# A change to a kernel

A Trainium2 kernel in Tile. Each change is traced through the code before it is run; then its result is given, and at the end why.

## The inputs

From the reference program:

~~~python
D_MODEL = 1024
BATCH = 1
SEQ = 512
DEPTH = 1
MLA_HEADS = 4
QK_NOPE_DIM = 64
QK_ROPE_DIM = 32
V_HEAD_DIM = 64
Q_RANK = D_MODEL // 4
KV_RANK = D_MODEL // 8
ROPE_BASE = 10000.0
Q_BLOCK = 128
SG_GROUPS = 4
SG_WIDTH = D_MODEL // 4
SG_CHUNK = 128
CONV_WIDTH = D_MODEL // 4
CONV_K = 3
POOL_WINDOWS = (2, 4, 8, 16)
POOL_WIDTH = D_MODEL // 4
POOL_GROUP = POOL_WIDTH // 4
N_BRANCH = 4
D_FF = 4 * D_MODEL
EPS = 1e-6
N_IN = Q_RANK + KV_RANK + QK_ROPE_DIM + 2 * SG_WIDTH + 3 * CONV_WIDTH + POOL_WIDTH + N_BRANCH * D_MODEL
kernel_name = 'hybrid_gated_mla_sgmlp_conv_pool_block'
_first_inputs = setup_inputs
_narrow_inputs = setup_inputs
~~~

The reference program's inputs, by name, type and shape:

~~~text
x: float32 [1, 512, 1024]
positions: int32 [1, 512]
norm_mix_pre: float32 [1, 1024]
w_in: float32 [1, 1024, 6048]
gate_b: float32 [1, 4096]
q_norm: float32 [1, 256]
w_uq: float32 [1, 256, 384]
kv_norm: float32 [1, 128]
w_ukv: float32 [1, 128, 512]
w_br_mla: float32 [1, 256, 1024]
sg_ln_g: float32 [1, 256]
sg_ln_b: float32 [1, 256]
sg_w: float32 [1, 4, 128, 128]
sg_b: float32 [1, 4, 128]
w_br_sg: float32 [1, 256, 1024]
conv_w: float32 [1, 3, 256]
w_br_conv: float32 [1, 256, 1024]
pool_w: float32 [1, 4, 64, 64]
pool_scale: float32 [1, 256]
w_br_pool: float32 [1, 256, 1024]
w_out: float32 [1, 1024, 1024]
norm_mix_post: float32 [1, 1024]
norm_ffn_pre: float32 [1, 1024]
w_ff1: float32 [1, 1024, 4096]
w_ff2: float32 [1, 4096, 1024]
norm_ffn_post: float32 [1, 1024]
~~~

## The kernel

This version passes the check below.

~~~python
import math
from contextlib import ExitStack
import numpy as np
import concourse.bass as bass
import concourse.tile as tile
from concourse import mybir
from concourse.masks import make_identity
F32 = mybir.dt.float32
F32R = mybir.dt.float32r
I32 = mybir.dt.int32
AF = mybir.ActivationFunctionType
ALU = mybir.AluOpType
AX = mybir.AxisListType
PSUM = bass.MemoryType.PSUM
P = 128
S = 512
NT = S // P
D = 1024
KD = D // P
H = 4
DN, DR, DV = 64, 32, 64
DQ = DN + DR
QR, KVR = 256, 128
NA = QR + KVR + DR
SGW = 256
DFF = 4096
NFF = DFF // P
EPS = 1e-6
WINDOWS = (2, 4, 8, 16)
WARM = 8
TWO_PI = 2.0 * math.pi
def _pieces(v, bits):
    out = []
    for b in bits:
        if b is None or v == 0.0:
            out.append(float(np.float32(v)))
            v = 0.0
            continue
        m, e = math.frexp(v)
        c = math.ldexp(round(math.ldexp(m, b)), e - b)
        out.append(c)
        v -= c
    return out
def _centred(v):
    return v - TWO_PI * round(v / TWO_PI)
_C0 = dict(gpre=KD, invf=16)
_C1 = dict(gateb=32, qn=2, kvn=1, convw=6, pscale=2, invw=2, invc=32, sgb=256, lng=256, lnb=256, sgw=512)
def _cols(spec):
    at, o = {}, 0
    for k, n in spec.items():
        at[k] = (o, o + n)
        o += n
    return at, o
C0, NC0 = _cols(_C0)
C1, NC1 = _cols(_C1)
def build(ctx, tc, d, out):
    nc = tc.nc
    DVE, POOL = nc.vector, nc.gpsimd
    class InOrder:
        def __init__(self, engine, on):
            self.engine, self.on = engine, on
        def __getattr__(self, name):
            op = getattr(self.engine, name)
            def issue(*a, **k):
                ins = op(*a, **k)
                if self.on:
                    tc.keep_in_program_order(ins)
                return ins
            return issue
    PE, ACT = InOrder(nc.tensor, True), InOrder(nc.scalar, False)
    def f(t):
        return t.bitcast(F32)
    const = ctx.enter_context(tc.tile_pool(name="const", bufs=1))
    wp = ctx.enter_context(tc.tile_pool(name="wp", bufs=1))
    def load(src, n=1024):
        raw = wp.tile([P, 1024], F32, tag="raw", name="raw", bufs=3)
        nc.sync.dma_start(raw[:, :n], src)
        return raw
    def split_w(raw, n=1024):
        hi = wp.tile([P, 1024], F32R, tag="wh", name="wh", bufs=5)
        lo = wp.tile([P, 1024], F32R, tag="wl", name="wl", bufs=5)
        ACT.copy(hi[:, :n], raw[:, :n])
        DVE.tensor_tensor(lo[:, :n], raw[:, :n], f(hi)[:, :n], ALU.subtract)
        return hi, lo
    def weights(src, n=1024):
        return split_w(load(src, n), n)
    def mm3(ps, lhs, rhs, start, stop):
        PE.matmul(ps, lhs[0], rhs[0], start=start, stop=False)
        PE.matmul(ps, lhs[0], rhs[1], start=False, stop=False)
        PE.matmul(ps, lhs[1], rhs[0], start=False, stop=stop)
    def sl(pair, *ix):
        return pair[0][ix], pair[1][ix]
    def rsqrt(dst, src, n):
        POOL.tensor_tensor(dst, src, nhalf[:, :n], ALU.pow)
    c0 = const.tile([P, NC0], F32, name="c0")
    c1 = const.tile([P, NC1], F32, name="c1")
    pos = const.tile([P, NT], I32, name="pos")
    POOL.dma_start(pos, d["pos"])
    ident = const.tile([P, P], F32, name="ident")
    make_identity(nc, ident)
    ones = const.tile([P, P], F32, name="ones")
    POOL.memset(ones, 1.0)
    nhalf = const.tile([P, 8], F32, name="nhalf")
    POOL.memset(nhalf, -0.5)
    warm = const.tile([P, P], F32, name="warm")
    DVE.memset(warm, 0.0)
    act0 = const.tile([P, 1], F32, name="act0")
    ACT.copy(act0, warm[:, :1])
    mask = const.tile([P, P], F32, name="mask")
    POOL.memset(mask, 0.0)
    POOL.affine_select(out=mask, in_=mask, compare_op=ALU.is_ge, fill=-3.0e38, base=0,
                       pattern=[[-1, P]], channel_multiplier=1)
    def k0(n):
        return c0[:, C0[n][0]:C0[n][1]]
    def k1(n):
        return c1[:, C1[n][0]:C1[n][1]]
    s1 = ctx.enter_context(ExitStack())
    zp = s1.enter_context(tc.tile_pool(name="zp", bufs=1))
    outs = s1.enter_context(tc.tile_pool(name="outs", bufs=1))
    gp = s1.enter_context(tc.tile_pool(name="gp", bufs=1))
    mm = ctx.enter_context(tc.tile_pool(name="mm", bufs=8, space=PSUM))
    def bank(name):
        return mm.tile([P, 512], F32, tag="mm", name=name)
    ps = bank("warm")
    for _ in range(WARM):
        PE.matmul(ps[:, :P], warm, warm, start=True, stop=True)
    zh = zp.tile([P, KD, S], F32R, name="zh")
    zl = zp.tile([P, KD, S], F32R, name="zl")
    z = (zh, zl)
    rbc = zp.tile([P, S], F32, name="rbc")
    rx = zp.tile([P, NT], F32, name="rx")
    cs = zp.tile([P, 2, NT, 16], F32, name="cs")
    def halves(name):
        return [outs.tile([P, 2, S], F32R, name=f"{name}{c}") for c in "hl"]
    aT, bT, cT, dT = halves("a"), halves("b"), halves("c"), halves("d")
    s2 = ExitStack()
    st = s2.enter_context(tc.tile_pool(name="st", bufs=1, reuse_waits="tile"))
    groups = ((0, 1), (1, 2), (2, 4), (4, 6), (6, 8))
    xts, was = [], []
    for a, b in groups:
        xt = st.tile([P, 2, S], F32, tag="xT", name="xT", bufs=4)
        if a == 0:
            nc.sync.dma_start(xt[:, 0, :S // 2], d["xT"][:, 0, :S // 2])
            nc.sync.dma_start(c0, d["c0"])
        else:
            nc.sync.dma_start(xt[:, :b - a, :], d["xT"][:, a:b, :])
        xts.append(xt)
        wa = st.tile([P, 2, NA], F32, tag="wA", name="wA", bufs=3)
        nc.sync.dma_start(wa[:, :b - a, :], d["wA"][:, a:b, :])
        was.append(wa)
        if a == 0:
            nc.sync.dma_start(xt[:, 0, S // 2:], d["xT"][:, 0, S // 2:])
    wv = [load(d["wV"][i]) for i in range(2)]
    wah = st.tile([P, KD, NA], F32R, name="wah")
    wal = st.tile([P, KD, NA], F32R, name="wal")
    cos, sin = cs[:, 0], cs[:, 1]
    def rope_tables():
        n2, n1 = 2.0 ** 22, 2.0 ** 11
        c_a, c_b, c_c = _pieces(TWO_PI, (12, 12, None))
        ph = _pieces(_centred(n2), (11, 11, None))
        th = _pieces(_centred(n1), (11, 11, None))
        def small(name, dt=F32):
            return st.tile([P, NT, 16], dt, name=name)
        posf = st.tile([P, NT], F32, name="posf")
        DVE.tensor_copy(posf, pos)
        ang, ii = small("ang"), small("ii", I32)
        kn, km, kk_, sres, lres = small("kn"), small("km"), small("kk"), small("sres"), small("lres")
        DVE.tensor_tensor(ang, posf.unsqueeze(2).broadcast_to([P, NT, 16]),
                          k0("invf").unsqueeze(1).broadcast_to([P, NT, 16]), ALU.mult)
        def rint(dst, src, scale):
            DVE.tensor_scalar(ii, src, scale, None, ALU.mult)
            DVE.tensor_copy(dst, ii)
        def fma(dst, a, c, b):
            DVE.scalar_tensor_tensor(dst, a, c, b, ALU.mult, ALU.add)
        rint(kn, ang, 1.0 / n2)
        fma(ang, kn, -n2, ang)
        rint(km, ang, 1.0 / n1)
        fma(lres, km, -n1, ang)
        DVE.tensor_scalar(sres, km, th[0], None, ALU.mult)
        fma(sres, kn, ph[0], sres)
        rint(kk_, sres, 1.0 / TWO_PI)
        fma(sres, kk_, -c_a, sres)
        fma(sres, kk_, -c_b, sres)
        fma(sres, km, th[1], sres)
        fma(sres, kn, ph[1], sres)
        fma(sres, kk_, -c_c, sres)
        fma(sres, km, th[2], sres)
        fma(sres, kn, ph[2], sres)
        rint(kk_, lres, 1.0 / TWO_PI)
        fma(lres, kk_, -c_a, lres)
        fma(lres, kk_, -c_b, lres)
        fma(lres, kk_, -c_c, lres)
        DVE.tensor_tensor(sres, sres, lres, ALU.add)
        rint(kk_, sres, 1.0 / TWO_PI)
        fma(sres, kk_, -c_a, sres)
        fma(sres, kk_, -c_b, sres)
        fma(sres, kk_, -c_c, sres)
        top = 3.1415925
        DVE.tensor_scalar(sres, sres, top, -top, ALU.min, ALU.max)
        DVE.scalar_tensor_tensor(lres, sres, -1.0, sres, ALU.mult, ALU.max)
        DVE.tensor_scalar(lres, lres, -1.0, 0.5 * math.pi, ALU.mult, ALU.add)
        return lres, sres
    psA = [bank("psA") for _ in range(NT)]
    for (a, b), xt, wa in zip(groups, xts, was):
        if a == 1:
            angles = rope_tables()
        for k in range(a, b):
            g = k0("gpre")[:, k:k + 1]
            if k == 0:
                DVE.tensor_copy(wah[:, k, :], wa[:, k - a, :])
            for c in (slice(0, S // 2), slice(S // 2, S)) if k == 0 else (slice(0, S),):
                ACT.activation(zh[:, k, c], xt[:, k - a, c], AF.Copy, scale=g)
                ins = DVE.scalar_tensor_tensor(zl[:, k, c], xt[:, k - a, c], g, f(zh)[:, k, c], ALU.mult, ALU.subtract)
                if k == 0:
                    tc.keep_in_program_order(ins)
            if k:
                ACT.copy(wah[:, k, :], wa[:, k - a, :])
            DVE.tensor_tensor(wal[:, k, :], wa[:, k - a, :], f(wah)[:, k, :], ALU.subtract)
            for i, (zz, ww) in enumerate(((zh, wah), (zl, wah), (zh, wal))):
                for t in range(NT):
                    PE.matmul(psA[t][:, :NA], zz[:, k, t * P:(t + 1) * P], ww[:, k, :],
                              start=k == 0 and i == 0, stop=k == KD - 1 and i == 2)
    wv = [split_w(w) for w in wv]
    ssx = st.tile([P, NT], F32, name="ssx")
    for t in range(NT):
        xk = st.tile([P, D], F32, tag="xk", name="xk", bufs=3)
        nc.sync.dma_start(xk, d["x"][t * P:(t + 1) * P, :])
        ACT.activation(xk, xk, AF.Square, accum_out=ssx[:, t:t + 1])
    ACT.on = True
    ACT.activation(cos, angles[0], AF.Sin)
    ACT.activation(sin, angles[1], AF.Sin)
    DVE.tensor_scalar(ssx, ssx, 1.0 / D, EPS, ALU.mult, ALU.add)
    rsqrt(rx, ssx, NT)
    dg = gp.tile([P, S], F32, tag="g", name="dg", bufs=6)
    for t in range(NT):
        DVE.tensor_scalar(dg[:, t * P:(t + 1) * P], ident, rx[:, t:t + 1], None, ALU.mult)
    nc.sync.dma_start(c1, d["c1"])
    s2.close()
    s3 = ExitStack()
    sp = s3.enter_context(tc.tile_pool(name="sp", bufs=1, reuse_waits="tile"))
    bp = s3.enter_context(tc.tile_pool(name="bp", bufs=1, reuse_waits="tile"))
    def split(dst, j, src):
        ACT.copy(dst[0][:, j, :], src)
        DVE.tensor_tensor(dst[1][:, j, :], src, f(dst[0])[:, j, :], ALU.subtract)
    ahead = {}
    def feature_block(name, i):
        w = ahead.pop((name, i), None) or weights(d[name][i])
        ps = bank("fb")
        for k in range(KD):
            mm3(ps, sl(w, slice(None), slice(k * P, (k + 1) * P)), sl(z, slice(None), k, slice(None)), k == 0, k == KD - 1)
        return ps
    def branches():
        gv = bp.tile([P, NT, SGW], F32, name="gv")
        mv = bp.tile([P, NT, 2], F32, name="mv")
        rv = bp.tile([P, NT], F32, name="rv")
        wsg = bp.tile([P, 4, P], F32, name="wsg")
        wpo = bp.tile([P, 2, P], F32, name="wpo")
        for t in range(NT):
            ps = bank("sgv")
            for k in range(KD):
                mm3(ps[:, :SGW], sl(z, slice(None), k, slice(t * P, (t + 1) * P)),
                    sl(wv[k // 4], slice(None), slice((k % 4) * SGW, (k % 4 + 1) * SGW)), k == 0, k == KD - 1)
            ACT.activation(gv[:, t, :], ps[:, :SGW], AF.Gelu_apprx_tanh, scale=rx[:, t:t + 1])
            bs = bp.tile([P, 6], F32, tag="bs", name="bs", bufs=2)
            DVE.bn_stats(bs, gv[:, t, :])
            DVE.bn_aggr(mv[:, t, :], bs)
            yield
        POOL.affine_select(out=wsg, in_=k1("sgw").rearrange("p (g t) -> p g t", g=4), compare_op=ALU.is_ge,
                           fill=0.0, base=0, pattern=[[0, 4], [1, P]], channel_multiplier=-1)
        POOL.memset(wpo, 0.0)
        for g in range(4):
            o = (g % 2) * 64
            nc.sync.dma_start(wpo[o:o + 64, g // 2, o:o + 64], d["wpool"][g])
        def scaled(dst, i):
            DVE.tensor_tensor(dst, feature_block("wF", i), rbc, ALU.mult)
        def tmp(name, n=S):
            return bp.tile([P, 528], F32, tag=name, name=name)[:, :n]
        us_ = []
        for j in range(2):
            u = bp.tile([P, S], F32, tag="po", name="gu", bufs=2)
            scaled(u, j)
            ACT.activation(u, u, AF.Gelu_apprx_tanh)
            us_.append(u)
            yield
            if j:
                continue
            DVE.tensor_scalar(rv, mv[:, :, 1], EPS, None, ALU.add)
            rsqrt(rv, rv, NT)
            for t in range(NT):
                DVE.tensor_scalar(gv[:, t, :], gv[:, t, :], mv[:, t, 0:1], rv[:, t:t + 1], ALU.subtract, ALU.mult)
                DVE.tensor_tensor(gv[:, t, :], gv[:, t, :], k1("lng"), ALU.mult)
                DVE.tensor_tensor(gv[:, t, :], gv[:, t, :], k1("lnb"), ALU.add)
        for j in range(2):
            ps = bank("sg")
            for n in range(NT):
                for gg in range(2):
                    g = 2 * j + gg
                    PE.matmul(ps[gg * 64:(gg + 1) * 64, n * P:(n + 1) * P], gv[:, n, g * 64:(g + 1) * 64], wsg[:, g, :],
                              start=True, stop=True)
            s = tmp("s")
            DVE.tensor_tensor(s.rearrange("p (n t) -> p n t", n=NT), ps.rearrange("p (n t) -> p n t", n=NT),
                              k1("sgb")[:, j * P:(j + 1) * P].unsqueeze(1).broadcast_to([P, NT, P]), ALU.add)
            DVE.tensor_tensor(s, us_[j], s, ALU.mult)
            split(bT, j, s)
        def mix(j, po):
            ps = bank("pm")
            PE.matmul(ps, wpo[:, j, :], po, start=True, stop=True)
            sc = k1("pscale")[:, j:j + 1]
            ACT.activation(dT[0][:, j, :], ps, AF.Copy, scale=sc)
            DVE.scalar_tensor_tensor(dT[1][:, j, :], ps, sc, f(dT[0])[:, j, :], ALU.mult, ALU.subtract)
        pooled = []
        for j in range(2):
            pp = tmp("zc", S + 16)
            POOL.memset(pp[:, :16], 0.0)
            scaled(pp[:, 16:], 8 + j)
            src, sums, w = pp, [], 1
            while w < WINDOWS[2 * j + 1]:
                dst = tmp(("u", "s")[len(sums) % 2], S + 16)
                a = 2 * w - 1
                DVE.tensor_tensor(dst[:, a:], src[:, a:], src[:, a - w:S + 16 - w], ALU.add)
                sums.append(dst)
                src, w = dst, 2 * w
            po = bp.tile([P, S], F32, tag="po", name="po", bufs=2)
            for gg in range(2):
                r = slice(gg * 64, (gg + 1) * 64)
                sw = sums[-2 + gg]
                DVE.scalar_tensor_tensor(po[r], sw[r, 16:], k1("invw")[r, j:j + 1], pp[r, 16:], ALU.mult, ALU.subtract)
                DVE.tensor_tensor(po[r, :16], sw[r, 16:32], k1("invc")[r, j * 16:(j + 1) * 16], ALU.mult)
                DVE.tensor_tensor(po[r, :16], po[r, :16], pp[r, 16:32], ALU.subtract)
            pooled.append(po)
            yield
        cw = k1("convw")
        for j in range(2):
            zc = tmp("zc", S + 2)
            xin, y = tmp("u"), tmp("s")
            POOL.memset(zc[:, :2], 0.0)
            scaled(xin, 2 + 3 * j)
            mix(j, pooled[j])
            yield
            scaled(zc[:, 2:], 3 + 3 * j)
            DVE.tensor_tensor(zc[:, 2:], zc[:, 2:], xin, ALU.mult)
            DVE.tensor_scalar(y, zc[:, 0:S], cw[:, j * 3:j * 3 + 1], None, ALU.mult)
            for k in (1, 2):
                DVE.scalar_tensor_tensor(y, zc[:, k:k + S], cw[:, j * 3 + k:j * 3 + k + 1], y, ALU.mult, ALU.add)
            yield
            bg = tmp("u")
            scaled(bg, 4 + 3 * j)
            DVE.tensor_tensor(y, y, bg, ALU.mult)
            split(cT, j, y)
            yield
    def gate(b, i):
        ps = feature_block("wG", 4 * b + i)
        g = gp.tile([P, S], F32, tag="g", name="g", bufs=6)
        DVE.tensor_tensor(g, ps, rbc, ALU.mult)
        return g
    gates = []
    def merge(b):
        for i, g in enumerate(gates):
            ACT.activation(g, g, AF.Sigmoid, bias=k1("gateb")[:, i * 8 + b:i * 8 + b + 1])
        w = weights(d["wB"][b])
        prev = None
        for i, br in ((1, bT), (2, cT), (3, dT), (0, aT)):
            g = gates[i]
            ps = bank("y")
            for k in range(2):
                mm3(ps, sl(w, slice(None), slice((2 * i + k) * P, (2 * i + k + 1) * P)),
                    sl(br, slice(None), k, slice(None)), k == 0, k == 1)
            DVE.tensor_tensor(g, g, ps, ALU.mult)
            if prev is not None:
                DVE.tensor_tensor(g, g, prev, ALU.add)
            prev = g
        ACT.copy(mh[:, b, :], prev)
        DVE.tensor_tensor(ml[:, b, :], prev, f(mh)[:, b, :], ALU.subtract)
        gates.clear()
    others = branches()
    done = object()
    def other():
        if next(others, done) is done and len(gates) < 4:
            gates.append(gate(0, len(gates)))
    s3a = ExitStack()
    ap_ = s3a.enter_context(tc.tile_pool(name="ap", bufs=1, reuse_waits="tile"))
    cA = ap_.tile([P, NT, NA], F32, name="cA")
    ssc = ap_.tile([P, 2, NT], F32, name="ssc")
    rc = ap_.tile([P, 2, NT], F32, name="rc")
    sq = ap_.tile([P, QR], F32, name="sq")
    for t in range(NT):
        ACT.activation(sq, psA[t][:, :QR], AF.Square, accum_out=ssc[:, 0, t:t + 1])
        ACT.activation(sq[:, :KVR], psA[t][:, QR:QR + KVR], AF.Square, accum_out=ssc[:, 1, t:t + 1])
    ahead["wF", 0] = weights(d["wF"][0])
    wq = weights(d["uq"], 2 * H * DQ)
    wk = weights(d["ukv"], H * (DN + DV))
    DVE.tensor_tensor(rc[:, 0], rx, rx, ALU.mult)
    for j, n in enumerate((QR, KVR)):
        DVE.tensor_tensor(ssc[:, j], ssc[:, j], rc[:, 0], ALU.mult)
        DVE.tensor_scalar(ssc[:, j], ssc[:, j], 1.0 / n, EPS, ALU.mult, ALU.add)
    rsqrt(rc.rearrange("p a t -> p (a t)"), ssc.rearrange("p a t -> p (a t)"), 2 * NT)
    for j in range(2):
        DVE.tensor_tensor(rc[:, j], rc[:, j], rx, ALU.mult)
    for t in range(NT):
        ACT.activation(cA[:, t, :QR], psA[t][:, :QR], AF.Copy, scale=rc[:, 0, t:t + 1])
        DVE.tensor_scalar(cA[:, t, QR:QR + KVR], psA[t][:, QR:QR + KVR], rc[:, 1, t:t + 1], None, ALU.mult)
        DVE.tensor_scalar(cA[:, t, QR + KVR:], psA[t][:, QR + KVR:NA], rx[:, t:t + 1], None, ALU.mult)
    def rope(x1, x2, cos, sin, tmp):
        a, b, c, e = tmp
        DVE.tensor_tensor(a, x1, cos, ALU.mult)
        DVE.tensor_tensor(b, x2, sin, ALU.mult)
        DVE.tensor_tensor(c, x2, cos, ALU.mult)
        DVE.tensor_tensor(e, x1, sin, ALU.mult)
        DVE.tensor_tensor(x1, a, b, ALU.subtract)
        DVE.tensor_tensor(x2, c, e, ALU.add)
    def rtmp():
        return [ap_.tile([P, 4, 16], F32, tag=f"rt{j}", name=f"rt{j}", bufs=2) for j in range(4)]
    rope(cA[:, :, NA - 32:NA - 16], cA[:, :, NA - 16:], cos, sin, rtmp())
    other()
    other()
    psr = bank("psr")
    for t in range(NT):
        PE.matmul(psr[:, t * P:(t + 1) * P], ones, dg[:, t * P:(t + 1) * P], start=True, stop=True)
    DVE.tensor_copy(rbc, psr)
    other()
    other()
    def transposed(dst, src, scale):
        ps = bank("tr")
        for t in range(NT):
            PE.transpose(ps[:, t * P:(t + 1) * P], src(t), ident)
        ACT.activation(dst[0], ps, AF.Copy, scale=scale)
        DVE.scalar_tensor_tensor(dst[1], ps, scale, f(dst[0]), ALU.mult, ALU.subtract)
    cq, ck = cT, sl(dT, slice(None), 0, slice(None))
    for j in range(2):
        transposed(sl(cq, slice(None), j, slice(None)), lambda t: cA[:, t, j * P:(j + 1) * P], k1("qn")[:, j:j + 1])
    transposed(ck, lambda t: cA[:, t, QR:QR + P], k1("kvn"))
    qT = [[sp.tile([DQ, S], F32R, name=f"q{c}{h}") for c in "hl"] for h in range(H)]
    kT = [[sp.tile([DQ, S], F32R, name=f"k{c}{h}") for c in "hl"] for h in range(H)]
    def split_rows(dst, rows, src):
        ACT.copy(dst[0][rows, :], src)
        DVE.tensor_tensor(dst[1][rows, :], src, f(dst[0])[rows, :], ALU.subtract)
    v = sp.tile([P, NT, H * DV], F32, name="v")
    ACT.on = False
    other()
    ps = bank("kr")
    for t in range(NT):
        PE.transpose(ps[:DQ, t * P:(t + 1) * P], cA[:, t, NA - DQ:], ident)
    for h in range(H):
        split_rows(kT[h], slice(DN, DQ), ps[DN:DQ, :])
    q = ap_.tile([P, NT, H * DQ], F32, name="q")
    qr = q[:, :, H * DN:].rearrange("p t (h e) -> p t h e", h=H)
    for t in range(NT):
        ps = bank("q")
        for k in range(2):
            mm3(ps[:, :H * DQ], sl(cq, slice(None), k, slice(t * P, (t + 1) * P)),
                sl(wq, slice(None), slice(k * H * DQ, (k + 1) * H * DQ)), k == 0, k == 1)
        ACT.copy(q[:, t], ps[:, :H * DQ])
        rope(qr[:, t, :, :16], qr[:, t, :, 16:],
             cos[:, t].unsqueeze(1).broadcast_to([P, H, 16]), sin[:, t].unsqueeze(1).broadcast_to([P, H, 16]), rtmp())
    for j in range(2):
        ps = bank("kn")
        mm3(ps, sl(wk, slice(None), slice(j * P, (j + 1) * P)), ck, True, True)
        split_rows(kT[2 * j], slice(0, DN), ps[:DN, :])
        split_rows(kT[2 * j + 1], slice(0, DN), ps[DN:, :])
    for t in range(NT):
        ps = bank("v")
        mm3(ps[:, :H * DV], sl(ck, slice(None), slice(t * P, (t + 1) * P)), sl(wk, slice(None), slice(H * DN, 512)), True, True)
        ACT.copy(v[:, t, :], ps[:, :H * DV])
    other()
    for j in range(3):
        ps = bank("qT")
        for t in range(NT):
            PE.transpose(ps[:, t * P:(t + 1) * P], q[:, t, j * P:(j + 1) * P], ident)
        if j < 2:
            split_rows(qT[2 * j], slice(0, DN), ps[:DN, :])
            split_rows(qT[2 * j + 1], slice(0, DN), ps[DN:, :])
        else:
            for h in range(H):
                split_rows(qT[h], slice(DN, DQ), ps[h * DR:(h + 1) * DR, :])
    other()
    s3a.close()
    scale = DQ ** -0.5
    s3c = ExitStack()
    tp = s3c.enter_context(tc.tile_pool(name="tp", bufs=1, reuse_waits="tile"))
    po, sums, held = {}, {}, {}
    def scores(t, h):
        n = (t + 1) * P
        if h == 0:
            sums[t] = tp.tile([P, H], F32, tag="sums", name="sums", bufs=2)
        ps = bank("s")
        wide = max(n, 2 * P)
        mm3(ps[:, :wide], sl(qT[h], slice(None), slice(t * P, n)), sl(kT[h], slice(None), slice(0, wide)), True, True)
        DVE.tensor_tensor(ps[:, t * P:n], ps[:, t * P:n], mask, ALU.add)
        m = tp.tile([P, 2], F32, tag="m", name="m", bufs=3)
        DVE.reduce_max(m[:, 0:1], ps[:, :n], axis=AX.X)
        DVE.tensor_scalar(m[:, 1:2], m[:, 0:1], -scale, None, ALU.mult)
        p = tp.tile([P, S], F32, tag="p", name="p", bufs=3)
        ACT.activation(p[:, :n], ps[:, :n], AF.Exp, bias=m[:, 1:2], scale=scale, accum_out=sums[t][:, h:h + 1])
        held[t, h] = p
    def turn(t, h):
        p, n = held.pop((t, h)), (t + 1) * P
        ps = bank("pT")
        for j in range(t + 1):
            PE.transpose(ps[:, j * P:(j + 1) * P], p[:, j * P:(j + 1) * P], ident)
        pT = tp.tile([P, S], F32, tag="pT", name="pT", bufs=3)
        ACT.copy(pT[:, :n], ps[:, :n])
        held[t, h] = pT
    def values(t, h):
        pT = held.pop((t, h))
        if h == 0:
            po[t] = bank("po")
        for j in range(t + 1):
            PE.matmul(po[t][:, h * DV:(h + 1) * DV], pT[:, j * P:(j + 1) * P], v[:, j, h * DV:(h + 1) * DV],
                      start=j == 0, stop=j == t)
        if h == H - 1:
            r = tp.tile([P, H], F32, tag="rs", name="rs", bufs=2)
            DVE.reciprocal(r, sums[t])
            o = tp.tile([P, H, DV], F32, tag="o", name="o", bufs=2)
            DVE.tensor_tensor(o, po[t][:, :H * DV].rearrange("p (h e) -> p h e", h=H),
                              r.unsqueeze(2).broadcast_to([P, H, DV]), ALU.mult)
            held[t] = o
    def heads(t):
        o = held.pop(t).rearrange("p h e -> p (h e)")
        ps = bank("oT")
        for j in range(2):
            PE.transpose(ps[:, j * P:(j + 1) * P], o[:, j * P:(j + 1) * P], ident)
        src = ps[:, :2 * P].rearrange("p (j q) -> p j q", j=2)
        dst = sl(aT, slice(None), slice(None), slice(t * P, (t + 1) * P))
        ACT.copy(dst[0], src)
        DVE.tensor_tensor(dst[1], src, f(aT[0])[:, :, t * P:(t + 1) * P], ALU.subtract)
    steps = [(t, h) for t in reversed(range(NT)) for h in range(H)]
    for i in range(len(steps) + 6):
        if i < len(steps):
            scores(*steps[i])
        if i % 2 == 0:
            other()
        if 0 <= i - 2 < len(steps):
            turn(*steps[i - 2])
        if 0 <= i - 4 < len(steps):
            values(*steps[i - 4])
        if 0 <= i - 6 < len(steps) and steps[i - 6][1] == H - 1:
            heads(steps[i - 6][0])
    for _ in others:
        pass
    s3c.close()
    s3.close()
    right = dict(side="right")
    xp = ctx.enter_context(tc.tile_pool(name="xp", bufs=1, reuse_waits="tile", **right))
    x1 = xp.tile([P, NT, D], F32, name="x1")
    gmix = xp.tile([P, D], F32, name="gmix")
    gffn = xp.tile([P, D], F32, name="gffn")
    r2 = xp.tile([P, NT], F32, name="r2")
    mp = ctx.enter_context(ExitStack())
    mpool = mp.enter_context(tc.tile_pool(name="mp", bufs=1, reuse_waits="tile", **right))
    mh = mpool.tile([P, KD, S], F32R, name="mh")
    ml = mpool.tile([P, KD, S], F32R, name="ml")
    mT = (mh, ml)
    for b in range(KD):
        while len(gates) < 4:
            gates.append(gate(b, len(gates)))
        merge(b)
    nc.sync.dma_start(gmix, d["gmix"].partition_broadcast(P))
    nc.sync.dma_start(gffn, d["gffn"].partition_broadcast(P))
    for t in range(NT):
        nc.sync.dma_start(x1[:, t, :], d["x"][t * P:(t + 1) * P, :])
    s1.close()
    hs = ExitStack()
    hp_ = hs.enter_context(tc.tile_pool(name="hp", bufs=1, reuse_waits="tile"))
    hh_ = hp_.tile([P, KD, S], F32R, name="hh")
    hl_ = hp_.tile([P, KD, S], F32R, name="hl")
    h2 = (hh_, hl_)
    ws = ExitStack()
    wk_ = ws.enter_context(tc.tile_pool(name="wk", bufs=1, reuse_waits="tile"))
    yg = wk_.tile([P, NT, D], F32, name="yg")
    stt = wk_.tile([P, NT, 4], F32, name="stt")
    def norm_scale(dst, tmp, a, b):
        DVE.tensor_scalar(tmp, b, a, 1.0 / D, ALU.add, ALU.mult)
        rsqrt(dst, tmp, 1)
    def ff1(j, w, ps, lo, hi):
        for k in range(KD):
            mm3(ps[:, lo:hi], sl(w, slice(None), slice(k * P, (k + 1) * P)), sl(h2, slice(None), k, slice(lo, hi)),
                k == 0, k == KD - 1)
    def turn_h(t):
        for j in range(2):
            pt = bank("tr2").rearrange("p (k q) -> p k q", k=4)
            for k in range(4):
                PE.transpose(pt[:, k, :], yg[:, t, (4 * j + k) * P:(4 * j + k + 1) * P], ident)
            dst = sl(h2, slice(None), slice(4 * j, 4 * j + 4), slice(t * P, (t + 1) * P))
            ACT.copy(dst[0], pt)
            DVE.tensor_tensor(dst[1], pt, f(hh_)[:, 4 * j:4 * j + 4, t * P:(t + 1) * P], ALU.subtract)
        sq = wk_.tile([P, D], F32, tag="sq", name="sq", bufs=2)
        ACT.activation(sq, x1[:, t, :], AF.Square, accum_out=stt[:, t, 3:4])
        DVE.tensor_scalar(stt[:, t, 3:4], stt[:, t, 3:4], 1.0 / D, EPS, ALU.mult, ALU.add)
        DVE.reciprocal(r2[:, t:t + 1], stt[:, t, 3:4])
    for hf in range(2):
        wo = [weights(d["wO"][hf, c]) for c in range(4)]
        for t in range(NT):
            ps = bank("wo")
            for k in range(KD):
                mm3(ps, sl(mT, slice(None), k, slice(t * P, (t + 1) * P)),
                    sl(wo[k // 2], slice(None), slice((k % 2) * 512, (k % 2 + 1) * 512)), k == 0, k == KD - 1)
            cols = slice(hf * 512, (hf + 1) * 512)
            sq = wk_.tile([P, D], F32, tag="sq", name="sq", bufs=2)
            ACT.activation(sq[:, :512], ps, AF.Square, accum_out=stt[:, t, hf:hf + 1])
            DVE.tensor_tensor(yg[:, t, cols], ps, gmix[:, cols], ALU.mult)
            if hf == 0:
                DVE.tensor_scalar(stt[:, t, 0:1], stt[:, t, 0:1], D * EPS, None, ALU.add)
                continue
            if t:
                turn_h(t - 1)
            norm_scale(stt[:, t, 2:3], stt[:, t, 3:4], stt[:, t, 0:1], stt[:, t, 1:2])
            for c in (slice(0, 512), slice(512, D)):
                DVE.scalar_tensor_tensor(x1[:, t, c], yg[:, t, c], stt[:, t, 2:3], x1[:, t, c], ALU.mult, ALU.add)
                DVE.tensor_tensor(yg[:, t, c], x1[:, t, c], gffn[:, c], ALU.mult)
    EARLY = 4
    early = []
    for j in range(EARLY):
        if j == EARLY - 1:
            turn_h(NT - 1)
        w, ps = weights(d["w1"][j]), bank("z")
        ff1(j, w, ps, 0, 256)
        early.append((j, w, ps))
    ws.close()
    mp.close()
    up = ctx.enter_context(tc.tile_pool(name="up", bufs=1, reuse_waits="tile", **right))
    u = [up.tile([P, 8, S], F32, name=f"u{j}") for j in range(4)]
    fo = up.tile([P, NT, 512], F32, name="fo")
    gpost = up.tile([P, D], F32, name="gpost")
    nc.sync.dma_start(gpost, d["gpost"].partition_broadcast(P))
    sst = up.tile([P, NT, 4], F32, name="sst")
    us = ctx.enter_context(tc.tile_pool(name="us", bufs=3, reuse_waits="tile", **right))
    acc = [bank("acc") for _ in range(NT)]
    pend = []
    def usplit(j):
        uj = u[j // 8][:, j % 8, :]
        uh = us.tile([P, S], F32R, tag="uh", name="uh")
        ul = us.tile([P, S], F32R, tag="ul", name="ul")
        DVE.tensor_copy(uh, uj)
        DVE.tensor_tensor(ul, uj, f(uh), ALU.subtract)
        return uh, ul
    def ff2(dst, j, w, us_, t, first=0, last=NFF - 1):
        mm3(dst[t], sl(us_, slice(None), slice(t * P, (t + 1) * P)), sl(w, slice(None), slice((j % 2) * 512, (j % 2 + 1) * 512)),
            j == first, j == last)
    w2 = {}
    def second(j, us_):
        if j % 2 == 0:
            w2[0] = weights(d["w2"][0, j // 2])
        for t in range(NT):
            ff2(acc, j, w2[0], us_, t)
    def finish(j, ps):
        r = us.tile([P, S], F32, tag="r", name="r", bufs=2)
        ACT.activation(r, ps, AF.Relu)
        ACT.activation(u[j // 8][:, j % 8, :], r, AF.Square)
        pend.append((j, usplit(j)))
    for j, w, ps in early:
        ff1(j, w, ps, 256, 512)
        finish(j, ps)
    for j in range(EARLY, NFF):
        w, ps = weights(d["w1"][j]), bank("z")
        ff1(j, w, ps, 0, 512)
        while len(pend) > 1:
            second(*pend.pop(0))
        finish(j, ps)
    while pend:
        second(*pend.pop(0))
    for t in range(NT):
        sq = us.tile([P, S], F32, tag="r", name="r", bufs=2)
        ACT.activation(sq, acc[t], AF.Square, scale=r2[:, t:t + 1], accum_out=sst[:, t, 0:1])
        DVE.tensor_scalar(sst[:, t, 0:1], sst[:, t, 0:1], D * EPS, None, ALU.add)
        DVE.scalar_tensor_tensor(fo[:, t, :], acc[t], r2[:, t:t + 1], gpost[:, :512], ALU.mult, ALU.mult)
    hs.close()
    lp = ctx.enter_context(tc.tile_pool(name="lp", bufs=1, reuse_waits="tile"))
    acc2 = [bank("acc2") for _ in range(NT)]
    LAST = 6
    held = []
    for j in range(NFF):
        if j % 2 == 0:
            w = weights(d["w2"][1, j // 2])
        us_ = usplit(j) if j < NFF - LAST else None
        if us_ is None:
            uh = lp.tile([P, S], F32R, name=f"luh{j}")
            ul = lp.tile([P, S], F32R, name=f"lul{j}")
            uj = u[j // 8][:, j % 8, :]
            DVE.tensor_copy(uh, uj)
            DVE.tensor_tensor(ul, uj, f(uh), ALU.subtract)
            held.append((j, w, (uh, ul)))
        else:
            for t in range(NT):
                ff2(acc2, j, w, us_, t)
    for t in range(NT):
        for j, w, us_ in held:
            ff2(acc2, j, w, us_, t)
        sq = us.tile([P, S], F32, tag="r", name="r", bufs=2)
        f2 = lp.tile([P, D], F32, tag="f2", name="f2", bufs=2)
        ACT.activation(sq, acc2[t], AF.Square, scale=r2[:, t:t + 1], accum_out=sst[:, t, 1:2])
        norm_scale(sst[:, t, 2:3], sst[:, t, 3:4], sst[:, t, 0:1], sst[:, t, 1:2])
        DVE.scalar_tensor_tensor(f2[:, 512:], acc2[t], r2[:, t:t + 1], gpost[:, 512:], ALU.mult, ALU.mult)
        DVE.scalar_tensor_tensor(f2[:, :512], fo[:, t, :], sst[:, t, 2:3], x1[:, t, :512], ALU.mult, ALU.add)
        nc.sync.dma_start(out[t * P:(t + 1) * P, :512], f2[:, :512])
        DVE.scalar_tensor_tensor(f2[:, 512:], f2[:, 512:], sst[:, t, 2:3], x1[:, t, 512:], ALU.mult, ALU.add)
        nc.sync.dma_start(out[t * P:(t + 1) * P, 512:], f2[:, 512:])
def layout(i):
    a = {k: np.asarray(v)[0] for k, v in i.items()}
    x = a["x"]
    wi = a["w_in"]
    o = np.cumsum([0, QR, KVR, DR, SGW, SGW, 256, 256, 256, 256])
    c = lambda v: np.ascontiguousarray(v)
    def kp(w):
        return w.reshape(-1, P, w.shape[1]).transpose(1, 0, 2)
    def blocks(w):
        k, n = w.shape
        return w.reshape(k // P, P, n // P, P).transpose(2, 1, 0, 3).reshape(n // P, P, -1)
    def pairs(w):
        k = w.shape[0]
        return c(w.reshape(k // 256, 2, P, 2, 512).transpose(3, 0, 2, 1, 4).reshape(2, k // 256, P, 1024))
    col = lambda v: v.reshape(-1, P).T
    every = lambda v: np.broadcast_to(v.reshape(1, -1), (P, v.size))
    g = {}
    g["xT"] = c(kp(x.T))
    g["x"] = c(x)
    g["pos"] = c(a["positions"].reshape(NT, P).T)
    g["wA"] = c(kp(wi[:, :NA]))
    g["wV"] = c(kp(wi[:, o[4]:o[5]]).reshape(P, 2, 1024).transpose(1, 0, 2))
    wx, wb, wc = (blocks(wi[:, o[n]:o[n + 1]]) for n in (5, 6, 7))
    g["wF"] = c(np.stack([*blocks(wi[:, o[3]:o[4]]), wx[0], wc[0], wb[0], wx[1], wc[1], wb[1], *blocks(wi[:, o[8]:o[9]])]))
    gb = blocks(wi[:, o[9]:]).reshape(4, 8, P, 1024).transpose(1, 0, 2, 3)
    g["wG"] = c(gb.reshape(32, P, 1024))
    br = np.concatenate([a["w_br_mla"], a["w_br_sg"], a["w_br_conv"], a["w_br_pool"]], 0)
    g["wB"] = c(blocks(br))
    uq = a["w_uq"].reshape(QR, H, DQ)
    g["uq"] = c(kp(np.concatenate([uq[:, :, :DN].reshape(QR, -1), uq[:, :, DN:].reshape(QR, -1)], 1)).reshape(P, -1))
    ukv = a["w_ukv"].reshape(KVR, H, DN + DV)
    g["ukv"] = c(np.concatenate([ukv[:, :, :DN].reshape(KVR, -1), ukv[:, :, DN:].reshape(KVR, -1)], 1))
    g["wpool"] = c(a["pool_w"])
    g["wO"] = pairs(a["w_out"])
    g["w1"] = c(blocks(a["w_ff1"]))
    g["w2"] = pairs(a["w_ff2"])
    for n, k in (("gmix", "norm_mix_post"), ("gffn", "norm_ffn_pre"), ("gpost", "norm_ffn_post")):
        g[n] = c(a[k])
    invf = (np.float32(10000.0) ** (-np.arange(0, DR, 2, dtype=np.float32) / np.float32(DR))).astype(np.float32)
    win = np.repeat(np.array(WINDOWS, np.float32), 64)
    cnt = np.minimum(np.arange(1, 17, dtype=np.float32)[None, :], win[:, None])
    g["c0"] = c(np.concatenate([col(a["norm_mix_pre"]), every(invf)], 1).astype(np.float32))
    parts = dict(
        gateb=col(a["gate_b"]), qn=col(a["q_norm"]), kvn=col(a["kv_norm"]),
        convw=a["conv_w"].reshape(3, 2, P).transpose(2, 1, 0).reshape(P, 6),
        pscale=col(a["pool_scale"]), invw=col(np.float32(1) / win),
        invc=(np.float32(1) / cnt).reshape(2, P, 16).transpose(1, 0, 2).reshape(P, 32),
        sgb=np.repeat(a["sg_b"].reshape(2, 2, 1, P), 64, axis=2).reshape(2, P, P).transpose(1, 0, 2).reshape(P, 256),
        lng=every(a["sg_ln_g"]), lnb=every(a["sg_ln_b"]),
        sgw=a["sg_w"].transpose(2, 0, 1).reshape(P, 512),
    )
    g["c1"] = c(np.concatenate([parts[k] for k in _C1], 1))
    return g
def kernel(**inputs):
    import concourse.bacc as bacc
    from concourse.bass_utils import run_bass_kernel_spmd
    arrays = layout(inputs)
    nc = bacc.Bacc("TRN2", target_bir_lowering=False, num_devices=1)
    d = {k: nc.dram_tensor(f"in_{k}", v.shape, mybir.dt.from_np(v.dtype), kind="ExternalInput").ap()
         for k, v in arrays.items()}
    out = nc.dram_tensor("out", (S, D), F32, kind="ExternalOutput").ap()
    with tile.TileContext(nc) as tc, ExitStack() as ctx:
        build(ctx, tc, d, out)
    r = run_bass_kernel_spmd(nc, [{f"in_{k}": v for k, v in arrays.items()}], core_ids=[0])
    return np.asarray(r.results[0]["out"]).reshape(1, S, D)
~~~

## The check

Each version is built for the chip and then run in the instruction-level simulator with its race detector on. The run must end, and the outputs must be finite and agree with the reference within bounds. A version can fail by a data race, a semaphore race, a deadlock, NaN or inf, wrong values, a read of memory that it has not written, or a refusal by the build. The simulator fills memory that was never written with NaN and refuses most reads of bytes that still belong to an earlier tile. Tile gives a tile its slot at its first write; tiles of one tag take their slots in the order in which the code first writes them, while other ready work may be reordered; a deadlock over slots is found when the kernel is built. The race detector takes semaphore waits and drains, with what follows from them, as order. Queue order serves between TensorE's matmuls and transposes, except in the row-tile case below; on another engine it does not order a compute instruction's write after an earlier compute instruction's read, whatever the distance. It also counts as data races, when nothing orders them, two engines on one PSUM bank and 32-partition quadrant, reads included; two matmuls from different row tiles of one tiling mode into one bank and quadrant; and two Pool instructions in which different Q7 cores both read or both write the same 16 partitions, the cores being counted from each operand's start partition. A wait on an engine's compute instruction covers its earlier compute instructions. Most reads of SBUF or PSUM bytes last written under another tensor's name are refused, padding included.

## Change 1, to the kernel above

~~~diff
--- before.py
+++ after.py
@@ -290,18 +290,19 @@
                 DVE.tensor_scalar(gv[:, t, :], gv[:, t, :], mv[:, t, 0:1], rv[:, t:t + 1], ALU.subtract, ALU.mult)
                 DVE.tensor_tensor(gv[:, t, :], gv[:, t, :], k1("lng"), ALU.mult)
                 DVE.tensor_tensor(gv[:, t, :], gv[:, t, :], k1("lnb"), ALU.add)
-        for j in range(2):
-            ps = bank("sg")
-            for n in range(NT):
-                for gg in range(2):
-                    g = 2 * j + gg
-                    PE.matmul(ps[gg * 64:(gg + 1) * 64, n * P:(n + 1) * P], gv[:, n, g * 64:(g + 1) * 64], wsg[:, g, :],
-                              start=True, stop=True)
-            s = tmp("s")
-            DVE.tensor_tensor(s.rearrange("p (n t) -> p n t", n=NT), ps.rearrange("p (n t) -> p n t", n=NT),
-                              k1("sgb")[:, j * P:(j + 1) * P].unsqueeze(1).broadcast_to([P, NT, P]), ALU.add)
-            DVE.tensor_tensor(s, us_[j], s, ALU.mult)
-            split(bT, j, s)
+        def spatial():
+            for j in range(2):
+                ps = bank("sg")
+                for n in range(NT):
+                    for gg in range(2):
+                        g = 2 * j + gg
+                        PE.matmul(ps[gg * 64:(gg + 1) * 64, n * P:(n + 1) * P], gv[:, n, g * 64:(g + 1) * 64], wsg[:, g, :],
+                                  start=True, stop=True)
+                s = tmp("s")
+                DVE.tensor_tensor(s.rearrange("p (n t) -> p n t", n=NT), ps.rearrange("p (n t) -> p n t", n=NT),
+                                  k1("sgb")[:, j * P:(j + 1) * P].unsqueeze(1).broadcast_to([P, NT, P]), ALU.add)
+                DVE.tensor_tensor(s, us_[j], s, ALU.mult)
+                split(bT, j, s)
         def mix(j, po):
             ps = bank("pm")
             PE.matmul(ps, wpo[:, j, :], po, start=True, stop=True)
@@ -329,6 +330,8 @@
                 DVE.tensor_tensor(po[r, :16], po[r, :16], pp[r, 16:32], ALU.subtract)
             pooled.append(po)
             yield
+            if j == 0:
+                spatial()
         cw = k1("convw")
         for j in range(2):
             zc = tmp("zc", S + 2)
~~~

### Trace

1. The diff, hunk by hunk.
 - Hunk 1 wraps the block `for j in range(2): ps = bank("sg") ... split(bT, j, s)` in `def spatial():`. The body is textually the same. It touches PSUM tag "mm" (8 banks), `gv`, `wsg`, `us_`, the `bp` tag "s", and `bT`.
 - Hunk 2 adds `if j == 0: spatial()` after the `yield` in the pooling loop. The block now runs when the generator is resumed after the first pooled block is written, so before `pooled` j=1 and before the conv loop. It touches the position of the "s" tiles and of the `us_` reads relative to tags "zc", "u", "s" and "po".

2. Names and scope. `spatial` is a closure inside `branches()`. `gv`, `wsg`, `us_`, `tmp`, `bT` and `split` are all bound before the call; `j` in the closure is its own local, so the outer `j == 0` is not disturbed. `pooled` and the outer `po` are not rebound. The call happens exactly once. No Python error arises here.

3. Writers of what `spatial` reads. `gv` is written by the Gelu and the three DVE normalising lines in the `us_` loop at j=0. `wsg` is written by `POOL.affine_select(out=wsg, ...)`. `us_[0]` and `us_[1]` are written by `scaled(u, j)` and the Gelu. All come earlier in program order, under the same names, so nothing is read before it is written. `bT` is first read in `merge`, after `for _ in others: pass`, so `split(bT, j, s)` still precedes it. That closes by the drain of the generator.

4. PSUM. The "sg" bank is allocated in a different place among the "mm" tiles. Each "sg" tile is written by matmuls and read by one DVE add. Its place among them shifts, but its release depends on that add alone, so the question becomes whether that add can run (step 6).

5. Slots of tag "po". Which tiles share it? `u = bp.tile([P, S], F32, tag="po", name="gu", bufs=2)` and `po = bp.tile([P, S], F32, tag="po", name="po", bufs=2)`. In code order of first writes:
 - gu0, at `scaled(u, 0)`: slot A.
 - gu1, at `scaled(u, 1)`: slot B.
 - po0, at the first `DVE.scalar_tensor_tensor(po[r], sw[r, 16:], ...)` with j=0, gg=0: needs A or B.
 - po1, with j=1: needs the next one.
 Who reads gu0 and gu1 last? Only `DVE.tensor_tensor(s, us_[j], s, ALU.mult)` reads them after the Gelu. Before the change those reads stood before the pooling loop, so both slots were free in turn when po0 and po1 came. Now both reads stand inside `spatial()`, after po0 has been written. A tile is released only after all its accessors, so po0's first write must wait for the mult on `us_[0]` (or on `us_[1]`, for the other slot).

6. Is that only a reordering, since other ready work may move ahead? Could the spatial mult be scheduled before po0's first write? The mult writes `s = tmp("s")`, whose tag is "s" in a pool opened with `bufs=1`, so there is a single slot. The first writes of tag "s" in code order must be listed. In the pooling loop with j=0, `while w < WINDOWS[2 * j + 1]` runs up to `WINDOWS[1]` = 4:
 - w=1: `len(sums)` = 0, dst is tag "u", then w=2.
 - w=2: `len(sums)` = 1, dst is tag "s", then w=4, and the loop ends.
 So sums = [u tile, s tile], and the s tile, s_pool0, takes the only "s" slot. Its first write comes in code before `spatial()`. The spatial s (s_sp0) is the next tile of that tag and, by the tag order, cannot be first written ahead of s_pool0.

7. When is s_pool0 released? Its readers are the po lines: `sw = sums[-2 + gg]`, where gg=0 gives sums[0] (tag "u") and gg=1 gives sums[1], which is s_pool0. Then `DVE.scalar_tensor_tensor(po[r], sw[r, 16:], ...)` and `DVE.tensor_tensor(po[r, :16], sw[r, 16:32], ...)` for rows 64 to 127 read it. Both write po0, so both need po0 to hold a slot.

8. The chain, put together:
 - po0's first write waits for a "po" slot, hence for the release of gu0 (or gu1).
 - gu0's release waits for `tensor_tensor(s, us_[0], s)` in `spatial`, which follows `tensor_tensor(s.rearrange..., ps..., sgb, ALU.add)`, the first write of s_sp0.
 - s_sp0's first write waits for the single "s" slot, hence for the release of s_pool0.
 - s_pool0's release waits for the gg=1 lines, which write po0.
 The chain closes on po0. gu1 offers no way out: its mult is in the j=1 trip of `spatial`, which uses s_sp1, later than s_sp0 in the same one-slot tag.

9. Could another slot break the cycle? "po" has `bufs=2`, both held by gu tiles; nothing else in that tag was freed. "s" has bufs=1: `tmp` passes no bufs and `bp` is opened with `bufs=1`. The cycle does not depend on timing or on the schedule, since every edge is a data dependence, a slot release, or the stated first-write order of a tag.

10. Remaining places, briefly. The pooling of j=1 uses WINDOWS[3] = 16, so sums go u, s, u, s, and their readers are in order. The conv loop's `y = tmp("s")` comes after. Neither adds an earlier fault. Within `spatial` the engines are as before: DVE reads one PSUM operand with an SBUF broadcast, and ACT and DVE read `s` in SBUF. No operand becomes illegal and the SBUF footprint is unchanged, since no tag or tile size was added.

11. Weighing. Names, written-before-read and operand legality all close. The circular wait between tag "po" (gu0 → po0) and tag "s" (s_pool0 → s_sp0) is certain on every schedule, and it is met when slots are allocated as the kernel is built, before any simulation. The forecast is a deadlock over slots, found by the build.

Verdict before the run: it deadlocks (chance of passing: 3 in 100).

### Result

The version deadlocked.

~~~text
DeadlockException: Deadlock detected!
Tile zc_912 (needed by I-913, InstMemset from kernel.py::315) is waiting for a slot of tag 'zc' (without tag= or offset=, a tile's tag is its name) of pool 'bp' (bufs=1); all of that tag's slots are held by zc_824.
Tile po_862 (needed by I-863, InstTensorScalarPtr from kernel.py::328) is waiting for a slot of tag 'po' (without tag= or offset=, a tile's tag is its name) of pool 'bp' (bufs=2); all of that tag's slots are held by gu_595, gu_759.
Tile s_893 (needed by I-894, InstTensorTensor from kernel.py::302) is waiting for a slot of tag 's' (without tag= or offset=, a tile's tag is its name) of pool 'bp' (bufs=1); all of that tag's slots are held by s_860.
Tile wh_1455 (needed by I-1457, InstTensorCopy from kernel.py::65) is waiting for a slot of tag 'wh' (without tag= or offset=, a tile's tag is its name) of pool 'wp' (bufs=5); all of that tag's slots are held by wh_1058, wh_1138, wh_1222, wh_1302, wh_1380.
Tile raw_1600 (needed by I-1601, InstDMACopy from kernel.py::77) is waiting for a slot of tag 'raw' (without tag= or offset=, a tile's tag is its name) of pool 'wp' (bufs=3); all of that tag's slots are held by raw_1453, raw_1512, raw_1561.
If the tiles on a line above must be live at the same time, raise bufs= for their tag or give some of them another tag.
  line 761, in kernel: with tile.TileContext(nc) as tc, ExitStack() as ctx:
~~~

## Trying a fix

Step 8 found this cycle: po_862 waits for gu_595 and gu_759, s_893 waits for s_860; the zc, wh and raw lines wait behind. The gu tiles need slots outside "po" without more SBUF; tag "g" of `gp` already has six slots of that shape.

~~~diff
--- before.py
+++ after.py
@@ -278,5 +278,5 @@
         us_ = []
         for j in range(2):
-            u = bp.tile([P, S], F32, tag="po", name="gu", bufs=2)
+            u = gp.tile([P, S], F32, tag="g", name="gu", bufs=6)
             scaled(u, j)
             ACT.activation(u, u, AF.Gelu_apprx_tanh)
~~~

The first pooled tile finds a free "po" slot, so s_pool0 is released and `spatial` can write its s. Tag "g" then takes dg, two gu tiles and four gates: seven for six slots, but dg ends at the psr matmuls and the gu tiles end in `spatial`. No bytes are added. The remaining risk is a fault in the shifted PSUM and attention order that the deadlock hid; it looks small. Chance of passing: 91 in 100.

The patched version passed the check.

The run confirms that two gu tiles outside "po" break the cycle and that tag "g" still builds without a new one; the patched version was not run on a chip. The patch cures the fault for the check and keeps `spatial()` after the first pooled block. It uses spare slots of "g" for the gu tiles until `spatial()` has read them: dg, the two gu tiles and the four gates of the first merge are seven tiles for six slots, so at least one of them must reuse a slot that dg or a gu tile held. The printed code shows no other place to mend.

## Why change 1 failed

The deciding rule is the check's statement: a tile gets its slot at its first write, and tiles of one tag are first written in code order, so no reordering puts a later tile of a tag first. Before the change, both last reads of the gu tiles stood in code before any pooling tile of tags "s" and "po" was first written, so each slot wait pointed backwards.

On a chip. The build stops while the instructions are being ordered, so no program exists and nothing reaches a chip.

The trace in hindsight. The forecast of a deadlock was right, and steps 5 to 8 decide it. Step 6 asks whether reordering could rescue the mult; the message answers with the wait on tag "s". Step 9 rightly looks for a free slot within "po" and "s"; the patched version shows that one of the same shape was to be had in tag "g" of another pool. The trace named the tag "zc" in step 1 but did not forecast its stall, and it did not name the tags "wh" and "raw", which stalled too.

To carry over. When a block that holds the last reads of one tag's tiles is moved past a later first write of that tag, list the first writes of every tag that the block and its new neighbours share, and look for a loop of slot waits, above all where a tag has a single slot.
